# Prompt load phase: splitting the PSUM evacuation of the turned input rows between ScalarE and VectorE, with the squares and the TensorE turns reordered

A Trainium2 kernel in raw Bass, reviewed for correctness before it was run.

## The reference

~~~python
import jax, jax.numpy as jnp
from jax import lax
import numpy as np
D_MODEL = 1024
BATCH = 1
SEQ = 1024
DEPTH = 2
DEC_BATCH = 8
DEC_SEQ = 4
PAST_LEN = 256
PAGE_SIZE = 128
N_A_LAYERS = DEPTH // 2
N_B_LAYERS = DEPTH - N_A_LAYERS
SGU_CHUNK = 128
SGU_GROUPS = 8
SGU_GROUP_DIM = D_MODEL // SGU_GROUPS
N_HEADS = 16
HEAD_DIM = D_MODEL // N_HEADS
SB_BLOCK = 128
SB_BIAS_INIT = -8.0
D_FF = ((8 * D_MODEL // 3 + 255) // 256) * 256
NORM_EPS = 1e-6
kernel_name = 'yoco_sgu_stickbreaking_decode_step'
def rmsnorm(x, g):
    xf = x.astype(jnp.float32)
    r = lax.rsqrt(jnp.mean(xf * xf, axis=-1, keepdims=True) + NORM_EPS)
    return (xf * r).astype(x.dtype) * g
def swiglu(x, wg, wu, wd):
    return (jax.nn.silu(x @ wg) * (x @ wu)) @ wd
def sgu_mixer(xn, w_in, v_g, ws, bs, w_out, chunk_len):
    B, T, _ = xn.shape
    z = jax.nn.gelu(xn @ w_in, approximate=False)
    u, v = jnp.split(z, 2, axis=-1)
    v = rmsnorm(v, v_g)
    vc = v.reshape(B, T // chunk_len, chunk_len, SGU_GROUPS, SGU_GROUP_DIM)
    mask = jnp.tril(jnp.ones((chunk_len, chunk_len), dtype=bool))
    w = jnp.where(mask, ws[:, :chunk_len, :chunk_len], 0.0)
    s = jnp.einsum('gts,bnsgd->bntgd', w, vc) + bs[:, :chunk_len].T[None, None, :, :, None]
    y = (u * s.reshape(B, T, D_MODEL)) @ w_out
    return y, v
def stick_breaking(q, k, v, bias, q_pos, k_pos):
    z = jnp.einsum('bthd,bshd->bhts', q, k).astype(jnp.float32) * (HEAD_DIM ** -0.5) \
        + bias.astype(jnp.float32)[None, :, None, None]
    causal = k_pos[None, :] < q_pos[:, None]
    log_beta = jax.nn.log_sigmoid(z)
    log_rest = jnp.where(causal, jax.nn.log_sigmoid(-z), 0.0)
    after = lax.cumsum(log_rest, axis=3, reverse=True) - log_rest
    a = jnp.where(causal, jnp.exp(log_beta + after), 0.0)
    out = jnp.einsum('bhts,bshd->bthd', a, v.astype(jnp.float32))
    return out.astype(q.dtype)
def stick_breaking_prompt(q, k, v, bias):
    B, T, H, Dh = q.shape
    nb = T // SB_BLOCK
    qb = q.reshape(B, nb, SB_BLOCK, H, Dh).transpose(1, 0, 2, 3, 4)
    qpos = jnp.arange(T, dtype=jnp.int32).reshape(nb, SB_BLOCK)
    kpos = jnp.arange(T, dtype=jnp.int32)
    out = lax.map(lambda a: stick_breaking(a[0], k, v, bias, a[1], kpos), (qb, qpos))
    return out.transpose(1, 0, 2, 3, 4).reshape(B, T, H, Dh)
def shared_kv(h, kv_norm_g, w_k, w_v):
    B, T, _ = h.shape
    hn = rmsnorm(h, kv_norm_g)
    k = (hn @ w_k).reshape(B, T, N_HEADS, HEAD_DIM)
    v = (hn @ w_v).reshape(B, T, N_HEADS, HEAD_DIM)
    return k, v
def setup_inputs(seed: int = 0) -> dict:
    key = jax.random.key(seed)
    ks = jax.random.split(key, 24)
    n_pages = PAST_LEN // PAGE_SIZE
    n_used = DEC_BATCH * n_pages
    n_phys = (n_used * 5) // 4
    def w(k, shape, fan_in):
        return jax.random.normal(k, shape, jnp.float32) * (fan_in ** -0.5)
    def gain(k, shape):
        return 1.0 + 0.02 * jax.random.normal(k, shape, jnp.float32)
    perm = jax.random.permutation(ks[4], n_phys)[:n_used]
    page_table = perm.reshape(DEC_BATCH, n_pages).astype(jnp.int32)
    return {
        'x_prompt': jax.random.normal(ks[0], (BATCH, SEQ, D_MODEL), jnp.float32),
        'x_sample': jax.random.normal(ks[1], (DEC_BATCH, DEC_SEQ, D_MODEL), jnp.float32),
        'cache_k': jax.random.normal(ks[2], (n_phys, PAGE_SIZE, N_HEADS, HEAD_DIM), jnp.float32),
        'cache_v': jax.random.normal(ks[3], (n_phys, PAGE_SIZE, N_HEADS, HEAD_DIM), jnp.float32),
        'page_table': page_table,
        'norm_mix_g': gain(ks[5], (DEPTH, D_MODEL)),
        'a_w_in': w(ks[6], (N_A_LAYERS, D_MODEL, 2 * D_MODEL), D_MODEL),
        'a_v_g': gain(ks[7], (N_A_LAYERS, D_MODEL)),
        'a_ws': w(ks[8], (N_A_LAYERS, SGU_GROUPS, SGU_CHUNK, SGU_CHUNK), SGU_CHUNK),
        'a_bs': 1.0 + 0.02 * jax.random.normal(ks[9], (N_A_LAYERS, SGU_GROUPS, SGU_CHUNK), jnp.float32),
        'a_w_out': w(ks[10], (N_A_LAYERS, D_MODEL, D_MODEL), D_MODEL),
        'kv_norm_g': gain(ks[11], (D_MODEL,)),
        'w_k': w(ks[12], (D_MODEL, D_MODEL), D_MODEL),
        'w_v': w(ks[13], (D_MODEL, D_MODEL), D_MODEL),
        'b_w_q': w(ks[14], (N_B_LAYERS, D_MODEL, D_MODEL), D_MODEL),
        'b_sb_bias': SB_BIAS_INIT + 0.1 * jax.random.normal(ks[21], (N_B_LAYERS, N_HEADS), jnp.float32),
        'b_w_o': w(ks[15], (N_B_LAYERS, D_MODEL, D_MODEL), D_MODEL),
        'norm_ffn_g': gain(ks[16], (DEPTH, D_MODEL)),
        'w_gate': w(ks[17], (DEPTH, D_MODEL, D_FF), D_MODEL),
        'w_up': w(ks[18], (DEPTH, D_MODEL, D_FF), D_MODEL),
        'w_down': w(ks[19], (DEPTH, D_FF, D_MODEL), D_FF),
        'norm_final_g': gain(ks[20], (D_MODEL,)),
    }
def reference(x_prompt, x_sample, cache_k, cache_v, page_table, norm_mix_g, a_w_in, a_v_g, a_ws, a_bs,
              a_w_out, kv_norm_g, w_k, w_v, b_w_q, b_sb_bias, b_w_o, norm_ffn_g, w_gate, w_up, w_down,
              norm_final_g):
    B, T, _ = x_prompt.shape
    DB, L, _ = x_sample.shape
    past = page_table.shape[1] * cache_k.shape[1]
    h_p, h_s = x_prompt, x_sample
    sgu_states = []
    for layer in range(DEPTH):
        if layer < N_A_LAYERS:
            i = layer
            yp, _ = sgu_mixer(rmsnorm(h_p, norm_mix_g[layer]), a_w_in[i], a_v_g[i], a_ws[i], a_bs[i],
                              a_w_out[i], SGU_CHUNK)
            ys, v_rows = sgu_mixer(rmsnorm(h_s, norm_mix_g[layer]), a_w_in[i], a_v_g[i], a_ws[i], a_bs[i],
                                   a_w_out[i], L)
            sgu_states.append(v_rows)
        else:
            if layer == N_A_LAYERS:
                k_p, v_p = shared_kv(h_p, kv_norm_g, w_k, w_v)
                k_s, v_s = shared_kv(h_s, kv_norm_g, w_k, w_v)
                k_past = cache_k[page_table].reshape(DB, past, N_HEADS, HEAD_DIM)
                v_past = cache_v[page_table].reshape(DB, past, N_HEADS, HEAD_DIM)
                k_all = jnp.concatenate([k_past, k_s], axis=1)
                v_all = jnp.concatenate([v_past, v_s], axis=1)
                kpos_s = jnp.arange(past + L, dtype=jnp.int32)
                qpos_s = past + jnp.arange(L, dtype=jnp.int32)
            j = layer - N_A_LAYERS
            q_p = (rmsnorm(h_p, norm_mix_g[layer]) @ b_w_q[j]).reshape(B, T, N_HEADS, HEAD_DIM)
            yp = stick_breaking_prompt(q_p, k_p, v_p, b_sb_bias[j]).reshape(B, T, D_MODEL) @ b_w_o[j]
            q_s = (rmsnorm(h_s, norm_mix_g[layer]) @ b_w_q[j]).reshape(DB, L, N_HEADS, HEAD_DIM)
            ys = stick_breaking(q_s, k_all, v_all, b_sb_bias[j], qpos_s, kpos_s).reshape(DB, L, D_MODEL) @ b_w_o[j]
        h_p = h_p + yp
        h_s = h_s + ys
        h_p = h_p + swiglu(rmsnorm(h_p, norm_ffn_g[layer]), w_gate[layer], w_up[layer], w_down[layer])
        h_s = h_s + swiglu(rmsnorm(h_s, norm_ffn_g[layer]), w_gate[layer], w_up[layer], w_down[layer])
    y_prompt = rmsnorm(h_p, norm_final_g)
    y_sample = rmsnorm(h_s, norm_final_g)
    sgu_v_sample = jnp.stack(sgu_states, axis=0)
    return (y_prompt, y_sample, k_p, v_p, k_s, v_s, sgu_v_sample)
_drawn_inputs = setup_inputs
def setup_inputs(seed=0):
    import zlib
    import numpy as np
    out = dict(_drawn_inputs(seed))
    spreads = {}
    factors = {'cache_k': 6.479,
     'cache_v': 5.131,
     'a_v_g': 8.328,
     'a_bs': 4.701,
     'kv_norm_g': 7.724,
     'b_w_q': 4.004,
     'b_sb_bias': 8.0,
     'norm_ffn_g': 3.193,
     'norm_final_g': 8.565}
    for name, (base, spread) in spreads.items():
        noise = np.random.default_rng([zlib.crc32(name.encode()), seed]).standard_normal(out[name].shape)
        drawn = base * np.exp(spread * noise) if base else spread * noise
        out[name] = __import__('jax').numpy.asarray(drawn.astype(out[name].dtype))
    for name, factor in factors.items():
        out[name] = (out[name] * factor).astype(out[name].dtype)
    return out
~~~

## The kernel before

This version passed the check below.

Parts that the change does not touch are left out, as marked.

~~~python
from contextlib import ExitStack
import concourse.bass as bass
from concourse import mybir
P = 128
F32 = mybir.dt.float32
F32R = mybir.dt.float32r
BF16 = mybir.dt.bfloat16
I32 = mybir.dt.int32
ALU = mybir.AluOpType
ACT = mybir.ActivationFunctionType
D = 1024
KT = D // P
SEQ = 1024
DB, DL = 8, 4
RS = DB * DL
R = SEQ + RS
RT = SEQ // P
NC = 3
CH = R // NC
HEADS, HD = 16, 64
PAIRS = HEADS // 2
DFF = 2816
FT = DFF // P
FG = FT // 2
PAST, PAGE = 256, 128
PAGES = PAST // PAGE
EPS = 1e-6
TB = 512
SP_CAP = 40.0
MASKED = -float(2 ** 100)
Q_SGU, Q_WOUT = 0, 16
R_O = 3 * PAIRS
HALF = D // 2
JOBS = ([(R_O + n // 2, n % 2) for n in range(12)] + [(n // 2, n % 2) for n in range(2 * R_O)]
        + [(R_O + n // 2, n % 2) for n in range(12, 2 * KT)])
NJ = len(JOBS)
J_KQV = 12
# ... lines 38 to 41 left out
T_SGU = 0
T_WOUT = T_SGU + 3 * KT
T_FFN = [T_WOUT + KT, 0]
T_KQV = T_FFN[0] + KT * FG
T_O = T_KQV + 2
T_FFN[1] = T_O + KT
X_LOAD = 0
X_ROWS = 1
X_WS = X_ROWS + 2 * RT + 1
X_NORM = [3 + 2 * RT + 1]
X_NORM.append(X_NORM[0] + NC)
X_VT = X_NORM[1] + NC
X_NORM.append(X_VT + 3 * KT)
X_NORM.append(X_NORM[2] + NC)
X_KV = X_NORM[3] + NC
X_ATT = X_KV + 3
X_NORM.append(X_ATT + 10 * PAIRS - 3)
X_Y = X_NORM[4] + NC
# ... lines 60 to 71 left out
FREED = freed_by()
STEPS = [(b, j, max(0, P * j - TB * b)) for b in (1, 0) for j in range((b + 1) * TB // P - 1, -1, -1)]
NS = len(STEPS)
FIRST = [s for s in range(NS) if s == 0 or STEPS[s - 1][0] != STEPS[s][0]]
LAST = {b: max(s for s in range(NS) if STEPS[s][0] == b) for b in (0, 1)}
CARRY = [s for s in range(NS) if STEPS[s][1] > 0]
NCARRY = len(CARRY)
CW, CS = (384, 384, 288), (0, 384, 768)
CP = (384, 384, 256)
V_CHUNKS = (2, 1, 0)
V_PARTS = ((6, 8), (3, 6), (0, 3))
X_ORDER = [("c", 0), ("p", 0), ("v", 2), ("c", 1), ("p", 1), ("v", 1), ("c", 2), ("v", 0), ("p", 2), ("c", 3),
           ("k", 0), ("c", 4), ("p", 3), ("k", 1), ("c", 5), ("k", 2), ("c", 6), ("c", 7), ("c", 8)]
X_LAST = [("c", 0), ("p", 0), ("v", 2), ("c", 1), ("v", 1), ("p", 1), ("c", 2), ("p", 2), ("p", 3), ("v", 0),
          ("u", 0), ("u", 1), ("u", 2), ("u", 3), ("u", 4), ("u", 5), ("u", 6), ("u", 7), ("u", 8)]
AUX_ORDER = [x for x in X_ORDER if x[0] in "kpv"]
AUX_LAST = [x for x in X_LAST if x[0] in "kpv"]
NA = len(AUX_ORDER)
# ... lines 90 to 92 left out
U_TILES = (2, 1, 0)
U_K = 6
O_ORDER = (3, 0, 1, 2, 4, 5, 6, 7)
PG = 4
Y_ROWS = (P, P, P, P, P, P, P, P, RS)
Y_BLOCKS = ((0, 1, 2), (3, 4, 5), (6, 7, RT))
Y_AFTER = {}
# ... lines 100 to 103 left out
Y_LAST = {Y_BLOCKS[_c][_j]: (_c, 1, _j) for _c in range(NC) for _j in range(3)}
# ... lines 105 to 107 left out
HK = KT // 2
HW = HK * P
FP = FT // 2
NU = 2 * FP
RING = 7
UNIT_ORDER = (1, 6, 5, 7, 4, 2, 3)
OPENING = ((0, 1), (1, 1), (0, 4), (1, 4), (0, 2), (1, 2), (0, 5), (1, 5), (0, 6), (1, 6), (0, 7), (1, 7), (0, 3), (1, 3))
PARTS = list(OPENING) + [(u, m) for u in range(2, NU) for m in UNIT_ORDER]
PRODUCTS = (list(OPENING[:12]) + [(2, 1), (2, 6)] + list(OPENING[12:]) + [(2, m) for m in (5, 4, 2, 7, 3)]
            + [(u, m) for u in range(3, NU) for m in UNIT_ORDER])
NPR = len(PRODUCTS)
BANKS_OF = {(0, 1): 0, (0, 2): 0, (0, 6): 0, (0, 7): 0, (0, 4): 2, (0, 5): 2, (0, 3): 2,
            (1, 1): 1, (1, 2): 1, (1, 6): 1, (1, 7): 1, (1, 4): 3, (1, 5): 3, (1, 3): 3}
UNIT_BANKS = {1: 0, 2: 0, 6: 1, 7: 1, 5: 2, 3: 2, 4: 3}
# ... lines 122 to 127 left out
T_ORDER = [(0, 4), (1, 4), (0, 5), (1, 5), (0, 6), (1, 6), (0, 7), (1, 7)] + [(u, m) for u in range(2, NU) for m in (5, 6, 4, 7)]
def turned_sum(layer, u, m):
    return len(T_ORDER) * layer + T_ORDER.index((u, m)) + 1
EVACS = ([("c11", 0), ("c11", 1), ("t1", 0), ("t1", 1), ("t6", 0), ("t6", 1), ("t3", 0), ("t3", 1), ("c21", 1), ("c21", 0),
# ... lines 132 to 136 left out
S_STEPS = [(x, j) for x in ("s1u", "s2", "s3", "s4") for j in range(HK)]
def s_step_at(layer, x, j):
    return len(S_STEPS) * layer + S_STEPS.index((x, j)) + 1
N_STEPS = [("ratio", 0)] + [("q11", j) for j in range(HK)] + [("q12", j) for j in range(HK)] + [("r2", 0)]
def n_step_at(layer, x, j):
    return len(N_STEPS) * layer + N_STEPS.index((x, j)) + 1
S_ORDER = (1, 2, 3, 4)
def s_part_at(layer, x, j):
    return 4 * HK * layer + HK * S_ORDER.index(x) + j + 1
S_LOWS = [(x, j) for x in (1, 2, 3, 4) for j in range(HK)]
def s_low_at(layer, x, j):
    return 4 * HK * layer + S_LOWS.index((x, j)) + 1
S_PLACE = {3: 0, 4: 1, 1: 2, 2: 3}
SUM_PLACE = {3: 0, 4: 1, 1: 3}
J_NEAR = 36
# ... lines 152 to 161 left out
SC = DB * 2 * DL
# ... lines 163 to 166 left out
def yoco_step(nc, x_prompt, x_sample, cache_k, cache_v, page_table, norm_mix_g, a_w_in, a_v_g, a_ws, a_bs, a_w_out,
# ... lines 168 to 171 left out
    with ExitStack() as ctx:
        def sb(name, shape, dt=F32, where=ctx):
            return where.enter_context(nc.sbuf_tensor(name, shape, dt))
        def sem(name):
            return ctx.enter_context(nc.semaphore(name))
# ... lines 177 to 189 left out
        K_HI, K_LO, Q_HI, Q_LO = range(4)
# ... lines 191 to 301 left out
        A_HI, A_LO, S_HI, S_LO = (a_hi_0, a_hi_1), (a_lo_0, a_lo_1), (s_hi_0, s_hi_1), (s_lo_0, s_lo_1)
        t1_own = (t1_0, t1_1)
        ring_own, ring_last = (ring_0, ring_1), (ring_last_0, ring_last_1)
        A_PLAIN, S_PLAIN = (a_plain_0, a_plain_1), (s_plain_0, s_plain_1)
# ... lines 306 to 311 left out
        h_dram = nc.dram_tensor("h_kept", (KT, P, R), F32, kind="Internal").ap()
        hid_dram = nc.dram_tensor("hid_kept", (FT, P, R), F32, kind="Internal").ap()
        o_dram = nc.dram_tensor("o_kept", (PAIRS - 1, P, R), F32, kind="Internal").ap()
        kept_hi = nc.dram_tensor("kept_hi", (NJ // 2, P, D), F32, kind="Internal").ap()
        kept_lo = nc.dram_tensor("kept_lo", (NJ // 2, P, D), F32, kind="Internal").ap()
        ys_row = r_row[0:RS, 0:D]
        ps = ctx.enter_context(nc.psum_tensor("ps", [P, 6, TB], F32))
        aux = ctx.enter_context(nc.psum_tensor("aux", [P, 2, TB], F32))
# ... lines 320 to 335 left out
        tile_out = sem("tile_out")
        aux_done = sem("aux_done")
        aux_out = sem("aux_out")
        x_sq = sem("x_sq")
# ... lines 340 to 519 left out
        def _(sync):
# ... lines 521 to 669 left out
            def k_pages(p, rnd, turned=None):
                for n in range(PG * rnd, PG * rnd + PG):
                    load_page(ck2, p, n, k_page[:, n % (2 * PG), :], kp_in[rnd % 2],
                              aux_done if n == PG * rnd and turned is not None else None, turned)
            def v_pages(p, used=None):
                for n in range(DB * PAGES):
# ... lines 676 to 890 left out
        def _(pe):
# ... lines 892 to 916 left out
            def row_sums(event):
                pe.wait_ge(sq_added, KT * event)
                for c in range(NC):
                    x = X_NORM[event] + c
                    aux_free(x)
                    mm(aux[:, x % 2, 0:CH], neg_ones[:], scratch[:, c * CH:c * CH + CH],
                       start=True, stop=True).then_inc(aux_done, 1)
            def to_rows(src, x, par):
                for rnd in range(3):
                    aux_free(x + rnd)
                    bank = aux[:, (par + rnd) % 2, :]
                    if rnd < 2:
                        for c in range(4):
                            at = (4 * rnd + c) * P
                            last = nc.tensor.transpose(bank[:, c * P:c * P + P], src[:, at:at + P], ident[:])
                    else:
                        last = nc.tensor.transpose(bank[0:RS, 0:P], src[:, SEQ:R], ident[:])
                    last.then_inc(aux_done, 1)
            pe.wait_ge(pool_const, 3)
            pe.wait_ge(gain_in, 16 * 5)
            nc.tensor.transpose(aux[:, 0, 0:7 * KT], gain_rows[:], ident[0:7 * KT, 0:7 * KT]).then_inc(aux_done, 1)
            def rows_turned(r):
                pe.wait_ge(x_in_s[r], 16)
                for n in range(2):
                    x = X_ROWS + 2 * r + n
                    aux_free(x)
                    for c in range(4):
                        at = (4 * n + c) * P
                        last = nc.tensor.transpose(aux[:, x % 2, c * P:c * P + P], x_in[:, r, at:at + P], ident[:])
                    last.then_inc(aux_done, 1)
            def samples_turned():
                pe.wait_ge(x_in_s[RT], 16)
                x = X_ROWS + 2 * RT
                aux_free(x)
                for k in range(KT):
                    last = nc.tensor.transpose(aux[:, x % 2, k * RS:k * RS + RS], xs_in[:, k * P:k * P + P],
                                               ident[0:RS, 0:RS])
                last.then_inc(aux_done, 1)
            def gate_weights_turned():
                pe.wait_ge(ws_in_s, 16)
                for n in range(2):
                    x = X_WS + n
                    aux_free(x)
                    for c in range(4):
                        last = nc.tensor.transpose(aux[:, x % 2, c * P:c * P + P], ws_in[:, 4 * n + c, :], ident[:])
                    last.then_inc(aux_done, 1)
            near_in = (near_hi, near_lo)
            def first_tiles(t, c, half):
                pe.wait_ge(w_ready, Q_SGU + t + 1)
                pe.wait_ge(in_ready, (3, 6, 8)[c])
                hi, lo = slot(Q_SGU + t)
                for k in range(4 * half, 4 * half + 4):
                    ks = slice(k * P, k * P + P)
                    for n, (w, x) in enumerate(((hi, near_hi), (hi, near_lo), (lo, near_hi))):
                        last = mm(ps[:, 3 * t + c, 0:CH], w[:, ks], x[:, k, c * CH:c * CH + CH],
                                  start=(k == 0 and n == 0), stop=(k == KT - 1 and n == 2))
                if c == NC - 1 and half == 1:
                    last.then_inc(tile_done, 1)
            for r in range(4):
                rows_turned(r)
            first_tiles(0, 0, 0)
            rows_turned(4)
            first_tiles(0, 0, 1)
            rows_turned(5)
            first_tiles(1, 0, 0)
            rows_turned(6)
            first_tiles(1, 0, 1)
            rows_turned(7)
            samples_turned()
            for t in range(2):
                for half in range(2):
                    first_tiles(t, 1, half)
            gate_weights_turned()
            first_tiles(0, 2, 0)
            first_tiles(0, 2, 1)
            first_tiles(1, 2, 0)
            pe.wait_ge(diag_done, RT + 1)
            for rnd in range(NC):
                x = X_NORM[0] + rnd
                aux_free(x)
                for c in range(4 * rnd, min(4 * rnd + 4, RT)):
                    last = mm(aux[:, x % 2, (c % 4) * P:(c % 4) * P + P], neg_ones[:], x_diag[:, c, :], start=True, stop=True)
                if rnd == 2:
                    last = mm(aux[:, x % 2, 0:RS], neg_ones[0:RS, :], x_diag[0:RS, RT, 0:RS], start=True, stop=True)
                last.then_inc(aux_done, 1)
            first_tiles(1, 2, 1)
            for i in range(1, KT // 2):
                for c in range(2):
                    project(2 * i + c, c, Q_SGU + 2 * i + c, Q_SGU + c, source=near_in)
            project(8, 0, Q_SGU + 8, Q_SGU + 8, source=near_in)
            row_sums(1)
            project(9, 1, Q_SGU + 9, Q_SGU + 9, source=near_in)
            def v_to_rows(g, par):
                pe.wait_ge(v_normed, g + 1)
                to_rows(v_all[:, g, :], X_VT + 3 * g, (X_VT + 3 * par) % 2)
            def spatial(g, par, t, tpar):
                pe.wait_ge(aux_out, X_VT + 3 * g + 3)
                bank_free(t)
                out = ps[:, 3 * tpar:3 * tpar + 3, :].rearrange("p c j -> p (c j)")
                w, w32 = ws_t[:, ds(g, 1), :], ws_s[:, ds(g, 1), :]
                for c in range(RT):
                    mm(out[:, c * P:c * P + P], sgu_row[:, par, c, :], w.rearrange("p o t -> p (o t)"),
                       start=True, stop=True)
                mm(out[:, SEQ:R], sgu_row[0:RS, par, RT, :], w32.rearrange("p o t -> p (o t)"),
                   start=True, stop=True).then_inc(tile_done, 1)
            pe.wait_ge(ws_masked, 2)
            pe.wait_ge(ws_s_in, 16 * DB)
            for i in range(3):
                for c in range(2):
                    if i + c > 0:
                        v_to_rows(2 * i + c + 1, c + 1)
                    project(10 + 4 * i + 2 * c, 0, Q_SGU + 10 + 2 * i + c, Q_SGU + 10 + c, source=near_in)
                    if i + c == 0:
                        v_to_rows(0, 0)
                        v_to_rows(1, 1)
                    spatial(2 * i + c, c, 11 + 4 * i + 2 * c, 1)
            v_to_rows(7, 1)
            spatial(6, 0, 22, 0)
            spatial(7, 1, 23, 1)
            def projections(t0, q0, first_input, source):
                project(t0, 0, q0, q0, first_input, source)
                project(t0 + 1, 1, q0 + 1, q0 + 1, source=source)
                for i in range(1, KT // 2):
                    for c in range(2):
# ... lines 1041 to 1240 left out
            def turn_rows(bank, src, rnd):
                for n in range(3 if rnd < 2 else 2):
                    last = nc.tensor.transpose(bank[:, n * P:n * P + P], src[:, n * P:n * P + P], ident[:])
                if rnd == 2:
                    last = nc.tensor.transpose(bank[0:RS, 2 * P:3 * P], src[:, 2 * P:2 * P + RS], ident[:])
                last.then_inc(aux_done, 1)
            def sample_scores(p, c, rnd):
                pe.wait_ge(aux_out, aux_at(p, ("p", rnd), not isinstance(p, int) or p < PAIRS - 1) + 1)
# ... lines 1249 to 1258 left out
            def x_turn(p, c, item, more):
# ... lines 1260 to 1299 left out
                elif kind == "p":
                    pe.wait_ge(kp_in[r % 2], 16 * PG * (2 * p + r // 2 + 1))
                    for i in range(PG):
                        last = nc.tensor.transpose(xb[:, i * P:i * P + P], k_page[:, PG * (r % 2) + i, :], ident[:])
                    last.then_inc(aux_done, 1)
                else:
                    pe.wait_ge(chunk_out, 9 * p + (NC + r if kind == "k" else V_CHUNKS.index(r)) + 1)
# ... lines 1307 to 1519 left out
            pe.wait_ge(unit_out, NC * len(U_TILES))
            for i, n in enumerate(O_ORDER):
                if i == 0:
                    pe.wait_ge(slab_in[1], 32 * (R_O // 2 + 2))
                elif i == 1:
                    pe.wait_ge(slab_in[0], 32 * (R_O // 2 + 4))
                elif n > 3:
                    pe.wait_ge(slab_in[(n + 1) % 2], 32 * (R_O // 2 + (3 + (n - 4) // 2 if n % 2 == 0 else 5 + (n - 5) // 2)))
                slot_n = 1 if n in (3, 4, 6) else 0
                bank_free(T_O + i)
                out = ps[:, 3 * (i % 2):3 * (i % 2) + 3, :]
                hi, lo = w_hi[:, slot_n], w_lo[:, slot_n]
                first_k = U_K if n in U_TILES else 0
                for k in range(first_k, KT):
                    if i == 0:
                        pe.wait_ge(in_ready, 32 + k + 1)
                    at = k if n not in (1, 2) else (KT - U_K) * (n - 1) + k - U_K
                    ks = slice(at * P, at * P + P)
                    for m, (w, x) in enumerate(((hi, in_hi), (hi, in_lo), (lo, in_hi))):
                        for c in range(NC):
                            last = mm(out[:, c, 0:CH], w[:, ks], x[:, k, c * CH:c * CH + CH],
                                      start=(k == first_k and m == 0), stop=(k == KT - 1 and m == 2))
                last.then_inc(tile_done, 1)
            ffn(1, 4, T_O)
        @block.scalar
        def _(act):
            fn = nc.scalar.activation
            def squares(k, src, buf, src_sem, value):
                act.wait_ge(src_sem, value)
                if not isinstance(k, int) or k >= 2:
                    act.wait_ge(sq_added, k - 1)
                fn(buf, src, ACT.Square).then_inc(sq_done, 1)
            def rms(event):
                for c in range(NC):
                    x = X_NORM[event] + c
                    act.wait_ge(aux_done, x + 1)
                    fn(scratch[:, c * CH:c * CH + CH], aux[:, x % 2, 0:CH], ACT.Sqrt, bias=eps[:, 0:1],
                       scale=-1.0 / D).then_inc(aux_out, 1)
            def rows_out(x, par, dst):
                for rnd in range(3):
                    act.wait_ge(aux_done, x + rnd + 1)
                    bank = aux[:, (par + rnd) % 2, :]
                    if rnd < 2:
                        nc.scalar.copy(dst[:, 4 * rnd:4 * rnd + 4, :],
                                       bank.rearrange("p (c m) -> p c m", c=4)).then_inc(aux_out, 1)
                    else:
                        nc.scalar.copy(dst[0:RS, RT, :], bank[0:RS, 0:P]).then_inc(aux_out, 1)
            def high(src, slot_k, dst=in_hi, gain=None):
                if gain is None:
                    nc.scalar.copy(dst[:, slot_k, :], src).then_inc(hi_done, 1)
                else:
                    col = KT * gain + slot_k
                    nc.scalar.mul(dst[:, slot_k, :], src, gains[:, col:col + 1]).then_inc(hi_done, 1)
            act.wait_ge(aux_done, 1)
            nc.scalar.copy(gains[:], aux[:, 0, 0:7 * KT]).then_inc(aux_out, 1)
            def part_cast(r):
                act.wait_ge(aux_out, X_ROWS + 2 * r + 2 if r < RT - 1 else X_WS)
                cols = slice(r * P, r * P + P if r < RT - 1 else R)
                nc.scalar.copy(near_hi[:, :, cols], h[:, :, cols]).then_inc(hi_done, 1)
            for r in range(RT):
                act.wait_ge(x_in_s[r], 16)
                if r >= 2:
                    act.wait_ge(x_sq, r - 1)
                fn(load_sq[:, r % 2, 0:D], x_in[:, r, :], ACT.Square, accum_out=r_col[:, r:r + 1]).then_inc(x_sq, 1)
                if r < RT - 1:
                    part_cast(r)
            act.wait_ge(x_in_s[RT], 16)
            act.wait_ge(x_sq, RT - 1)
            fn(load_sq[0:RS, 0, 0:D], xs_in[:], ACT.Square, accum_out=r_col[0:RS, RT:RT + 1]).then_inc(x_sq, 1)
            part_cast(RT - 1)
            act.wait_ge(x_sq, RT + 1)
            fn(r_col[:], r_col[:], ACT.Sqrt, bias=eps[:, 0:1], scale=1.0 / D).then_inc(x_root, 1)
            for n in range(2):
                act.wait_ge(aux_done, X_WS + n + 1)
                nc.scalar.copy(ws_t[:, 4 * n:4 * n + 4, :],
                               aux[:, (X_WS + n) % 2, :].rearrange("p (c m) -> p c m", c=4)).then_inc(aux_out, 1)
            for rnd in range(NC):
                x = X_NORM[0] + rnd
                act.wait_ge(aux_done, x + 1)
                w = min(TB, R - TB * rnd)
                nc.scalar.mul(r_row[:, TB * rnd:TB * rnd + w], aux[:, x % 2, 0:w], -1.0).then_inc(aux_out, 1)
            for n in range(KT):
                act.wait_ge(tile_out, n + 1)
                fn(v_all[:, n, :], ev[:, n % 2, :], ACT.Gelu).then_inc(v_act, 1)
                squares(n, v_all[:, n, :], ev[:, n % 2, :], v_act, n + 1)
            def gelu_u(g, par, t):
                act.wait_ge(tile_out, t + 1)
                if not isinstance(g, int) or g >= 2:
                    act.wait_ge(y_ready, g - 1)
                fn(u_t[:, par, :], ev[:, par, :], ACT.Gelu).then_inc(u_act, 1)
            gelu_u(0, 0, 8)
            rms(1)
            gelu_u(1, 1, 9)
            def v_rows_out(g, par, turn, done_t):
                if done_t is not None:
                    act.wait_ge(tile_done, done_t)
                    act.wait_ge(sgu_out[par], 16 * turn)
                rows_out(X_VT + 3 * g, (X_VT + 3 * par) % 2, sgu_row[:, par])
                act.wait_ge(aux_out, X_VT + 3 * g + 3)
                act.dma_start(sgu2[:, ds(g * P, P)], sgu_row[0:RS, par, RT, :]).then_inc(sgu_out[par], 16)
            v_rows_out(0, 0, 0, None)
            v_rows_out(1, 1, 0, None)
            v_rows_out(2, 0, 1, 12)
            gelu_u(2, 0, 10)
            v_rows_out(3, 1, 1, 14)
            gelu_u(3, 1, 12)
            for i in range(0, 2):
                for c in range(2):
                    v_rows_out(4 + 2 * i + c, c, 2 + i, 16 + 4 * i + 2 * c)
                    gelu_u(4 + 2 * i + c, c, 14 + 4 * i + 2 * c)
            for g in range(KT):
                act.wait_ge(y_ready, g + 1)
                if g == 0:
                    act.wait_ge(tile_done, tile_of_gate(KT - 1)[0] + 1)
                high(v_all[:, g, :], g, near_hi)
            def residual(t0, k0, buf, last_t, gain=None, dst=in_hi, order=range(KT)):
                act.wait_ge(tile_done, last_t)
                for i, n in enumerate(order):
                    squares(k0 + i, h[:, n, :], buf(i), tile_out, t0 + i + 1)
                    high(h[:, n, :], n, dst, gain)
            for n in range(2):
                act.wait_ge(sgu_out[n], 16 * KT // 2)
            act.wait_ge(in_ready, 2 * KT)
            def parted(layer, k0, gain, t):
                act.wait_ge(tile_done, t)
# ... lines 1645 to 1671 left out
            def part_high(layer, u, m):
# ... lines 1673 to 1680 left out
                if PARTS.index((u, m)) >= RING:
                    act.wait_ge(mult_done, ring_free(layer, u, m))
                nc.scalar.copy(hi, src).then_inc(part_hi, 1)
            def p1_copy(layer, u):
                dst = (t1_own[layer][:], s_sum(layer, 3, HK - 1))[u]
                act.wait_ge(mult_done, made(layer, u, 1))
                nc.scalar.copy(halved(dst), ps[:, 2 * u:2 * u + 2, 0:QC]).then_inc(p1_copied, 1)
            def p4_copy(layer, u):
                act.wait_ge(h_kept[HK + 1 + 2 * u], 16 * (1 + 2 * layer))
                act.wait_ge(in_ready, a_ready(layer, HK + 1 + 2 * u))
                act.wait_ge(mult_done, made(layer, u, 4))
                src = (ps[:, 4:6, 0:QC], aux[:, 0:2, 0:QC])[u]
                nc.scalar.copy(halved(gate_of(1 + 2 * u)), src).then_inc(p4_copied, 1)
            def s_high(layer, x, j):
                act.wait_ge(s_step, s_step_at(layer, {1: "s1u", 2: "s2", 3: "s3", 4: "s4"}[x], j))
                src = s_sum(layer, 4 if x == 2 else x, j)
                nc.scalar.copy(s_parts(layer, x)[0][:, j, :], src).then_inc(s_hi_done, 1)
            def silu(layer, p):
                act.wait_ge(rescaled, 2 * (FP * layer + p) + 1)
                gate = h[:, HK:KT, H2:R]
                fn(gate, gate, ACT.Silu).then_inc(silu_done, 1)
            def hid_high(layer, i):
# ... lines 1703 to 1705 left out
                else:
                    act.wait_ge(tile_done, T_FFN[layer] + KT * (i - 1))
                nc.scalar.copy(flat(S_HI[layer][:, 2 + i % 2]), hid_stage(layer, i)).then_inc(hid_hi_done, 1)
            def wd_high(layer, i):
                v = NU + i
# ... lines 1711 to 1715 left out
                raws = raw_of(layer, v)
                nc.scalar.copy(wd_parts(layer, i, 0)[0], raws[0])
                nc.scalar.copy(wd_parts(layer, i, 1)[0], raws[1]).then_inc(wd_hi_done, 1)
            parted(0, 8, G_FFN0, T_WOUT)
            def y_parts():
# ... lines 1721 to 1831 left out
            def rows_copied(bank, rnd, dst, x):
                act.wait_ge(aux_done, x + 1)
                if rnd < 2:
                    nc.scalar.copy(dst, bank[:, 0:3 * P].rearrange("p (c m) -> p c m", c=3)).then_inc(aux_out, 1)
                else:
                    nc.scalar.copy(dst[:, 0:2, :], bank[:, 0:2 * P].rearrange("p (c m) -> p c m", c=2))
                    nc.scalar.copy(dst[0:RS, 2, :], bank[0:RS, 2 * P:3 * P]).then_inc(aux_out, 1)
            def k_high(p, c, r):
                n, chunk = divmod(r, NC)
                act.wait_ge(chunk_out, 9 * p + NC + r + 1)
                if not isinstance(p, int) or p > 0:
                    act.wait_ge(z_done, NS * p)
                nc.scalar.copy(kq[:, 1 - c, (K_HI, Q_HI)[n], CS[chunk]:CS[chunk] + CP[chunk]],
                               staged[:, chunk].rearrange("p c m -> p (c m)")[:, 0:CP[chunk]]).then_inc(kq_hi, 1)
            def turned(p, c, item, more):
                kind, r = item
                x = aux_at(p, item, more)
                if kind == "p":
                    if r >= 2 or not isinstance(p, int) or p > 0:
                        act.wait_ge(s_scored, 4 * p + r - 1)
                    act.wait_ge(aux_done, x + 1)
                    nc.scalar.copy(k_page_t[:, r % 2], xb.rearrange("p (c m) -> p c m", c=4)).then_inc(aux_out, 1)
                elif kind == "k":
                    act.wait_ge(k_out, 32 + 64 * p + 16 * r)
# ... lines 1856 to 1873 left out
            def v_high(p, part, more):
# ... lines 1875 to 1878 left out
                act.wait_ge(aux_out, aux_at(p, ("v", V_CHUNKS[part]), more) + 1)
                nc.scalar.copy(v_part[:, j0:j1, 0:4:3, :], v_row[:, j0:j1, :].rearrange("p c (e d) -> p c e d", e=2))\
                    .then_inc(v_hi_done, 1)
            def crossed(p, b):
# ... lines 1883 to 1887 left out
                cols = slice(TB * b, TB * b + TB)
                nc.scalar.copy(o_t[0:HD, cols], ps[HD:P, 4, :])
                nc.scalar.copy(o_t[HD:P, cols], ps[0:HD, 5, :]).then_inc(o_crossed, 1)
            def sample_log(p):
                act.wait_ge(s_m, p + 1)
# ... lines 1893 to 1898 left out
            def sample_rows(p):
                act.wait_ge(s_pv, p + 1)
                nc.scalar.copy(s_row[:], aux[:, 1, 2 * P:4 * P].rearrange("p (h d) -> p h d", h=2)).then_inc(s_rows, 1)
            def o_high(n):
                if n < PAIRS - 2:
# ... lines 1904 to 2063 left out
            def split_first(t, n, src):
                act.wait_ge(tile_out, T_KQV + t + 1)
                nc.scalar.copy(kq[:, 0, n, :], src[:, 0:SEQ]).then_inc(kq_hi, 3)
            for n in range(KT):
                act.wait_ge(h_kept[n], 32)
            split_first(0, K_HI, k_first)
            for rnd in range(3):
                rows_copied(aux[:, (X_KV + rnd) % 2, :], rnd, k_row_first[:, 3 * rnd:3 * rnd + 3, :], X_KV + rnd)
            act.wait_ge(aux_out, X_KV + 3)
            write_rows(0, k_row_first, kp2, ks2, k_out)
            split_first(1, Q_HI, q_first)
            nc.scalar.preload_act_table_set("natural_log_exp_and_others")
            act.wait_ge(kq_ready, 6)
            pair(0, 0, past=False)
            for p in range(1, PAIRS - 1):
                pair(p, p % 2)
            last_pair(PAIRS - 1, 1)
            act.wait_ge(o_out, 2 * PAIRS)
            act.wait_ge(s_out, PAIRS)
            high(o_t[:], KT - 1)
            act.wait_ge(k_out, 32 + 64 * (PAIRS - 1))
            act.wait_ge(v_out, 32 * PAIRS)
            parted(1, 24, G_FFN1, T_O)
            ffn(1, 4, G_FFN1)
        @block.vector
        def _(dve):
            vec = nc.vector
            def low(k, src, slot_k, hi=in_hi, lo=in_lo, gain=None):
                dve.wait_ge(hi_done, k + 1)
                if gain is None:
                    vec.tensor_tensor(lo[:, slot_k, :], src, as32(hi[:, slot_k, :]), ALU.subtract)\
                        .then_inc(in_ready, 1)
                else:
                    col = KT * gain + slot_k
                    vec.scalar_tensor_tensor(lo[:, slot_k, :], src, gains[:, col:col + 1], as32(hi[:, slot_k, :]),
                                             ALU.mult, ALU.subtract).then_inc(in_ready, 1)
            def add_squares(k, buf, first):
                dve.wait_ge(sq_done, k + 1)
                if first:
                    vec.tensor_copy(scratch[:], buf).then_inc(sq_added, 1)
                else:
                    dve.wait_ge(sq_added, k)
                    vec.tensor_tensor(scratch[:], scratch[:], buf, ALU.add).then_inc(sq_added, 1)
            def row_scale(event, dst):
                dve.wait_ge(aux_out, X_NORM[event] + NC)
                vec.reciprocal(dst[:], scratch[:]).then_inc(r_done, 1)
                dve.wait_ge(r_done, event + 1)
            def scaled_out(t, par, dst):
                dve.wait_ge(tile_done, t + 1)
                vec.tensor_tensor(chunks(dst), ps[:, 3 * par:3 * par + 3, 0:CH], chunks(r_row[:]), ALU.mult)\
                    .then_inc(tile_out, 1)
            dve.wait_ge(pool_const, 3)
            dve.wait_ge(aux_out, 1)
            def part_low(r):
                dve.wait_ge(hi_done, r + 1)
                cols = slice(r * P, r * P + P if r < RT - 1 else R)
                vec.tensor_tensor(near_lo[:, :, cols], h[:, :, cols], as32(near_hi[:, :, cols]), ALU.subtract)\
                    .then_inc(in_ready, 1)
            for r in range(RT):
                for n in range(2):
                    x = X_ROWS + 2 * r + n
                    dve.wait_ge(aux_done, x + 1)
                    vec.tensor_copy(h[:, 4 * n:4 * n + 4, r * P:r * P + P],
                                    aux[:, x % 2, :].rearrange("p (c m) -> p c m", c=4)).then_inc(aux_out, 1)
                if r > 0:
                    dve.wait_ge(aux_out, X_ROWS + 2 * r)
                    part_low(r - 1)
            x = X_ROWS + 2 * RT
            dve.wait_ge(aux_done, x + 1)
            vec.tensor_copy(h[:, :, SEQ:R], aux[:, x % 2, 0:KT * RS].rearrange("p (k m) -> p k m", k=KT))\
                .then_inc(aux_out, 1)
            dve.wait_ge(aux_out, X_WS)
            part_low(RT - 1)
            dve.wait_ge(x_root, 1)
            vec.reciprocal(r_col[:], r_col[:]).then_inc(r_done, 1)
            dve.wait_ge(r_done, 1)
            for c in range(RT + 1):
                vec.tensor_scalar(x_diag[:, c, :], ident[:], r_col[:, c:c + 1], None, ALU.mult).then_inc(diag_done, 1)
            dve.wait_ge(aux_out, X_NORM[0] + NC)
            for n in range(2):
                scaled_out(n, n, ev[:, n, :])
                add_squares(n, ev[:, n, :], n == 0)
            for i in range(1, KT // 2):
                for c in range(2):
                    scaled_out(2 * i + c, c, ev[:, c, :])
                    add_squares(2 * i + c, ev[:, c, :], False)
            scaled_out(8, 0, ev[:, 0, :])
            row_scale(1, r_v)
            for g in range(KT):
                vec.scalar_tensor_tensor(v_all[:, g, :], v_all[:, g, :], gains[:, KT * G_V + g:KT * G_V + g + 1],
                                         r_v[:], ALU.mult, ALU.mult).then_inc(v_normed, 1)
            scaled_out(9, 1, ev[:, 1, :])
            dve.wait_ge(const_in, 32)
            def gated(g, par, t, tpar):
                dve.wait_ge(tile_done, t + 1)
                s = ps[:, 3 * tpar:3 * tpar + 3, :].rearrange("p c j -> p (c j)")
                vg = v_all[:, ds(g, 1), :].rearrange("p o r -> p (o r)")
                bg = bs_b[:, ds(g, 1), :]
                vec.tensor_tensor(vg[:, 0:SEQ].rearrange("p (c t) -> p c t", t=P),
                                  s[:, 0:SEQ].rearrange("p (c t) -> p c t", t=P),
                                  bg.to_broadcast([P, RT, P]), ALU.add).then_inc(s_added, 1)
                vec.tensor_tensor(vg[:, SEQ:R].rearrange("p (b t) -> p b t", t=DL),
                                  s[:, SEQ:R].rearrange("p (b t) -> p b t", t=DL),
                                  bg[:, :, 0:DL].to_broadcast([P, DB, DL]), ALU.add).then_inc(tile_out, 1)
                dve.wait_ge(tile_out, t + 1)
                dve.wait_ge(s_added, g + 1)
                dve.wait_ge(u_act, g + 1)
                vec.tensor_tensor(vg, vg, u_t[:, par, :], ALU.mult).then_inc(y_ready, 1)
            for i in range(0, 3):
                for c in range(2):
                    dve.wait_ge(u_act, 2 * i + c + 1)
                    scaled_out(10 + 4 * i + 2 * c, 0, ev[:, c, :])
                    gated(2 * i + c, c, 11 + 4 * i + 2 * c, 1)
            gated(6, 0, 22, 0)
            for g in range(KT):
                if g == 4:
                    gated(7, 1, 23, 1)
                low(8 + g, v_all[:, g, :], g, near_hi, near_lo)
            def residual(t0, k0, buf, first_in, gain=None, dst=(in_hi, in_lo), h_from=None, order=range(KT)):
                for i, n in enumerate(order):
                    if h_from is not None:
# ... lines 2185 to 2589 left out
            def chunk_evicted(p, c, r, more):
# ... lines 2591 to 2595 left out
                elif n == 1:
                    dve.wait_ge(aux_done, aux_at(p, ("v", chunk), more) + 1)
                else:
                    dve.wait_ge(aux_done, aux_at(p, ("k", chunk), more) + 1)
                    dve.wait_ge(kq_ready, 6 * (p + 1) + chunk + 1)
                w = CW[chunk]
# ... lines 2602 to 2899 left out
_INS = ['x_prompt', 'x_sample', 'cache_k', 'cache_v', 'page_table', 'norm_mix_g', 'a_w_in', 'a_v_g', 'a_ws', 'a_bs',
        'a_w_out', 'kv_norm_g', 'w_k', 'w_v', 'b_w_q', 'b_sb_bias', 'b_w_o', 'norm_ffn_g', 'w_gate', 'w_up',
        'w_down', 'norm_final_g']
_OUTS = [(1, SEQ, D), (DB, DL, D), (1, SEQ, HEADS, HD), (1, SEQ, HEADS, HD), (DB, DL, HEADS, HD),
         (DB, DL, HEADS, HD), (1, DB, DL, D)]
def kernel(**inputs):
# ... lines 2906 to 2910 left out
    for name in _INS:
        a = _np.ascontiguousarray(inputs[name])
        arrays[f"in_{name}_dram"] = a
        args.append(nc.dram_tensor(f"in_{name}_dram", a.shape, mybir.dt.from_np(a.dtype), kind="ExternalInput").ap())
    for i, shape in enumerate(_OUTS):
        args.append(nc.dram_tensor(f"out_{i}_dram", shape, F32, kind="ExternalOutput").ap())
# ... lines 2917 to 2920 left out
~~~

## The change

At the start of the kernel, TensorE turns the input rows into feature-major layout through the two `aux` banks. Previously VectorE alone copied both halves of every row block into `h`. The change gives the second half of each block to ScalarE (`half_copied`), moves the row squares three blocks later on ScalarE, and makes TensorE turn rows and samples earlier between the first weight tiles. The aim is a shorter load phase, with casts and first matmuls starting sooner.

~~~diff
--- before.py
+++ after.py
@@ -971,19 +971,18 @@
                         last = mm(ps[:, 3 * t + c, 0:CH], w[:, ks], x[:, k, c * CH:c * CH + CH],
                                   start=(k == 0 and n == 0), stop=(k == KT - 1 and n == 2))
                 if c == NC - 1 and half == 1:
                     last.then_inc(tile_done, 1)
-            for r in range(4):
+            for r in range(5):
                 rows_turned(r)
             first_tiles(0, 0, 0)
-            rows_turned(4)
+            rows_turned(5)
             first_tiles(0, 0, 1)
-            rows_turned(5)
+            rows_turned(6)
+            rows_turned(7)
             first_tiles(1, 0, 0)
-            rows_turned(6)
+            samples_turned()
             first_tiles(1, 0, 1)
-            rows_turned(7)
-            samples_turned()
             for t in range(2):
                 for half in range(2):
                     first_tiles(t, 1, half)
             gate_weights_turned()
@@ -1571,23 +1570,35 @@
                     col = KT * gain + slot_k
                     nc.scalar.mul(dst[:, slot_k, :], src, gains[:, col:col + 1]).then_inc(hi_done, 1)
             act.wait_ge(aux_done, 1)
             nc.scalar.copy(gains[:], aux[:, 0, 0:7 * KT]).then_inc(aux_out, 1)
+            def half_copied(r):
+                x = X_ROWS + 2 * r + 1
+                act.wait_ge(aux_done, x + 1)
+                act.wait_ge(aux_out, x)
+                nc.scalar.copy(h[:, 4:8, r * P:r * P + P],
+                               aux[:, x % 2, :].rearrange("p (c m) -> p c m", c=4)).then_inc(aux_out, 1)
             def part_cast(r):
                 act.wait_ge(aux_out, X_ROWS + 2 * r + 2 if r < RT - 1 else X_WS)
                 cols = slice(r * P, r * P + P if r < RT - 1 else R)
                 nc.scalar.copy(near_hi[:, :, cols], h[:, :, cols]).then_inc(hi_done, 1)
-            for r in range(RT):
+            def squared(r):
                 act.wait_ge(x_in_s[r], 16)
                 if r >= 2:
                     act.wait_ge(x_sq, r - 1)
                 fn(load_sq[:, r % 2, 0:D], x_in[:, r, :], ACT.Square, accum_out=r_col[:, r:r + 1]).then_inc(x_sq, 1)
+            for r in range(RT):
+                half_copied(r)
                 if r < RT - 1:
                     part_cast(r)
+                if r >= 3:
+                    squared(r - 3)
             act.wait_ge(x_in_s[RT], 16)
+            part_cast(RT - 1)
+            for r in range(RT - 3, RT):
+                squared(r)
             act.wait_ge(x_sq, RT - 1)
             fn(load_sq[0:RS, 0, 0:D], xs_in[:], ACT.Square, accum_out=r_col[0:RS, RT:RT + 1]).then_inc(x_sq, 1)
-            part_cast(RT - 1)
             act.wait_ge(x_sq, RT + 1)
             fn(r_col[:], r_col[:], ACT.Sqrt, bias=eps[:, 0:1], scale=1.0 / D).then_inc(x_root, 1)
             for n in range(2):
                 act.wait_ge(aux_done, X_WS + n + 1)
@@ -2119,15 +2130,14 @@
                 cols = slice(r * P, r * P + P if r < RT - 1 else R)
                 vec.tensor_tensor(near_lo[:, :, cols], h[:, :, cols], as32(near_hi[:, :, cols]), ALU.subtract)\
                     .then_inc(in_ready, 1)
             for r in range(RT):
-                for n in range(2):
-                    x = X_ROWS + 2 * r + n
-                    dve.wait_ge(aux_done, x + 1)
-                    vec.tensor_copy(h[:, 4 * n:4 * n + 4, r * P:r * P + P],
-                                    aux[:, x % 2, :].rearrange("p (c m) -> p c m", c=4)).then_inc(aux_out, 1)
+                x = X_ROWS + 2 * r
+                dve.wait_ge(aux_done, x + 1)
+                dve.wait_ge(aux_out, x)
+                vec.tensor_copy(h[:, 0:4, r * P:r * P + P],
+                                aux[:, x % 2, :].rearrange("p (c m) -> p c m", c=4)).then_inc(aux_out, 1)
                 if r > 0:
-                    dve.wait_ge(aux_out, X_ROWS + 2 * r)
                     part_low(r - 1)
             x = X_ROWS + 2 * RT
             dve.wait_ge(aux_done, x + 1)
             vec.tensor_copy(h[:, :, SEQ:R], aux[:, x % 2, 0:KT * RS].rearrange("p (k m) -> p k m", k=KT))\
~~~

## The check

The check is the build for the chip, then a run in the instruction-level simulator with its race detector on. The run must end, and the outputs must be finite and agree with the reference within bounds. The ways it can end:

A. it passes
B. a data race: two accesses to the same memory (SBUF, PSUM or DRAM) that nothing orders, a PSUM bank conflict among them
C. a semaphore race: a wait that different increments can meet, or an increment or clear that is not ordered with a wait and can change what the wait sees
D. deadlock or hang: instructions wait on each other for ever, whether the build finds the cycle, the simulator stops, or the run times out
E. NaN or inf turns up in an output or on the way
F. wrong values: finite, but they differ from the reference by more than the check allows
G. a read of memory that was never written or still holds another tile's data, or an access out of bounds
H. the build refuses the kernel: no space, an operand or instruction that the hardware rules do not allow, or a check of the builder such as low-precision accumulation
I. the chip stops the program with an error

## The review, before the run

**Numbering.** `RT = 8` and `X_ROWS = 1`, so row block r uses x = 1+2r in bank 1 and x = 2+2r in bank 0. The samples use x = 17 in bank 1, and `X_WS = 18` is bank 0 again. `aux_free` is not shown. With two banks it must wait for the evacuation of x-2, which is `aux_out >= x-1`. The review rests on that reading.

**Row loop, `aux_out`.** VectorE takes odd x behind `dve.wait_ge(aux_out, x)`. ScalarE takes even x behind `act.wait_ge(aux_out, x)`. Each increment for x = 1..16 therefore follows all earlier ones, so the count names a definite set of evacuations. Safe.

**`h` halves and casts.** `part_cast(r)` waits for `X_ROWS + 2 * r + 2`, which covers both halves. For r = 7 it waits for 18, meaning all of x = 0..17. `part_low(r)` waits for `hi_done`, which follows that cast. The halves written by the two engines are disjoint. Safe.

**Counts.** `hi_done` and `in_ready` still reach 8. `x_sq` still reaches 9, in the order 0..7 and then the samples. `load_sq` reuse stays guarded by `x_sq >= r-1`. Safe.

**Deadlock.** `first_tiles(0, 0, 0)` needs `in_ready >= 3`, which is `part_low(2)` in VectorE trip r = 3. Blocks 0..4 are already turned by then. `part_cast(7)` needs x = 17, which TensorE issues after `first_tiles(1, 0, 0)`; that needs only `w_ready >= 2` and again `in_ready >= 3`. No cycle is visible.

**Late squares.** `x_in` is now read after `part_cast(7)`. Anything that takes `in_ready >= 8` as a sign that `x_in` is free would race. The visible later users go through `x_root`; the queue code that loads data is not shown. Small risk.

**Numerics.** The fp32 copies, transposes and accumulation order are equivalent. `first_tiles` keeps its start and stop flags, and the `ps` banks stay separate from `aux`. Safe.

**The sample copy deserves the least trust.** After the loop, VectorE does `x = X_ROWS + 2 * RT`, `dve.wait_ge(aux_done, x + 1)`, then the copy with `.then_inc(aux_out, 1)`. There is no `dve.wait_ge(aux_out, x)` here. Earlier, VectorE itself had evacuated x = 16 just before, so program order was enough. Now x = 16 belongs to ScalarE, in `half_copied(7)`.

Possible indirect orderings, closed in turn:
- `aux_done >= 18` follows TensorE's `aux_free(17)`, which needs only `aux_out >= 16`, that is x = 0..15.
- VectorE's last `part_low(6)` needs `hi_done >= 7`. ScalarE raises that before `squared(3)` and `half_copied(7)`.
- `first_tiles(1, 0, 0)` adds only `w_ready >= 2` and `in_ready >= 3`.

None of these orders x = 17 after x = 16. ScalarE still has a 1024-element square and a 512-element copy to run, while VectorE has a 1024-element subtraction and a 256-element copy. Either can finish first.

The wait that suffers is in `gate_weights_turned()`: `aux_free(18)` is `aux_out >= 17`, meant to say that bank 0 (x = 16) has been read. From 16, the step to 17 can come from ScalarE's x = 16 or from VectorE's x = 17. If VectorE's comes first, TensorE may write bank 0 while ScalarE still reads it. The Trainium skill's page "PSUM — Partial Sum Buffer" calls such an overlap of one bank and quadrant a collision.

The tiles before the gate weights ask only for `w_ready >= 2` and `in_ready >= 6`, the latter being `part_low(5)`, so they do not order x = 16 either. In real time those matmuls probably give ScalarE long enough, so values would likely be right. A detector that follows orderings should still object to the semaphore, before or instead of the bank access.

The waits for 18 are sound, since they need both increments. A `dve.wait_ge(aux_out, x)` before the sample copy would restore the order.

A 0.17, B 0.11, C 0.66, D 0.03, E 0.005, F 0.01, G 0.005, H 0.005, I 0.005.

Forecast: C.

## The result

The version failed with a semaphore race.

~~~text
SemaphoreRace: PE (I-6598) waits for semaphore $128 aux_out >= 17, which can be met by Activation (I-25851) (incremented it to 17) and also by DVE (I-29373) (incremented it to 18): on hardware the wait may pass after either.
~~~

## The repair

A later version passed the same check. Against the failing version:

~~~diff
--- before.py
+++ after.py
@@ -2134,18 +2134,19 @@
                 x = X_ROWS + 2 * r
                 dve.wait_ge(aux_done, x + 1)
                 dve.wait_ge(aux_out, x)
                 vec.tensor_copy(h[:, 0:4, r * P:r * P + P],
                                 aux[:, x % 2, :].rearrange("p (c m) -> p c m", c=4)).then_inc(aux_out, 1)
                 if r > 0:
                     part_low(r - 1)
             x = X_ROWS + 2 * RT
             dve.wait_ge(aux_done, x + 1)
+            dve.wait_ge(aux_out, x)
             vec.tensor_copy(h[:, :, SEQ:R], aux[:, x % 2, 0:KT * RS].rearrange("p (k m) -> p k m", k=KT))\
                 .then_inc(aux_out, 1)
             dve.wait_ge(aux_out, X_WS)
             part_low(RT - 1)
             dve.wait_ge(x_root, 1)
             vec.reciprocal(r_col[:], r_col[:]).then_inc(r_done, 1)
             dve.wait_ge(r_done, 1)
             for c in range(RT + 1):
                 vec.tensor_scalar(x_diag[:, c, :], ident[:], r_col[:, c:c + 1], None, ALU.mult).then_inc(diag_done, 1)
~~~

## Why

**What the semaphore counts.** `aux_out` counts evacuations of the two `aux` banks. The copy into `gains` is evacuation 0. Row block r is x = 1+2r and x = 2+2r, so the eight blocks take x = 1..16. The samples are x = `X_ROWS + 2 * RT` = 17. A wait for value n is meant to say that evacuations 0..n-1 are done, which holds only if no later evacuation raises the count before one of these has.

**What the change broke.** Before it, VectorE made every copy from x = 1 to x = 17, so its own program order kept the increments in sequence. After it, even x belongs to ScalarE. Inside the row loops the order is rebuilt by `act.wait_ge(aux_out, x)` and `dve.wait_ge(aux_out, x)`. The sample copy after VectorE's loop got no such line. It still waits only for `dve.wait_ge(aux_done, x + 1)`.

**Why nothing else orders it.** The evacuation just before it, x = 16, is ScalarE's `half_copied(7)`.
- On `aux_free`'s two-bank reading, TensorE may write x = 17 once `aux_out` is 16. That proves x = 0..15 only.
- VectorE's `part_low(6)` needs `hi_done` at 7. ScalarE raises that in trip 6, before `half_copied(7)`.

**How the message arises.** With x = 0..15 done, the count is 16. The two remaining copies, on two engines, are unordered, and whichever comes first makes it 17. In this run Activation made it 17 and DVE made it 18, which is the intended order. PE waits for 17. By count this is `aux_free(X_WS)`, x = 18, in `gate_weights_turned()`: it must know that bank 0, last used by x = 16, has been read. Had DVE come first, the same wait could have passed with bank 0 still unread. That is the "may pass after either" of the tool.

**The repair.** Its one new line is `dve.wait_ge(aux_out, x)` before the sample copy, with x = 17. VectorE now starts that copy only after ScalarE has raised the count to 17. The step to 17 can then come only from x = 16, and the step to 18 only from x = 17. This cures the ordering and does not merely quiet the check. It adds no cycle, because `half_copied(7)` waits for `aux_done` at 17 and `aux_out` at 16, neither of which depends on the sample copy.

**What has nothing to do with it.** The repair leaves the rest of the change alone: the earlier turns on TensorE, the later `squared` calls, the moved `part_cast(RT - 1)` and the removed wait before `part_low(r - 1)`. The repaired version passed with them. `dve.wait_ge(aux_out, X_WS)` was sound all along, since 18 needs both increments.

**What is not settled.** The body of `aux_free` is left out. Tying PE's wait to x = 18 rests on the value 17 and on the two-bank scheme. No run shows the copies in the reverse order.

## On a chip

Harm is possible but looks unlikely: if VectorE's copy finished first, TensorE could write `aux` bank 0 while ScalarE still read it, which the PSUM page says raises an error and mostly gives the reader wrong data. Between the sample turns and the gate-weight turns, however, the code has TensorE issue five `first_tiles` calls of 12 matmuls each, so ScalarE's copy would have to be very late. This rests on that page and on the code's order; no chip run is shown.

## The review in hindsight

The review named the letter, the missing line, the wait that suffers and the two engines. The tool message agrees on the letter, the value 17 waited for by PE and the two engines; the repair adds the line that the review named. The deciding step was to ask what had ordered the sample copy before the change: "Earlier, VectorE itself had evacuated x = 16 just before, so program order was enough. Now x = 16 belongs to ScalarE". It then closed the indirect paths with numbers: `aux_free(17)` proves only x = 0..15, and `hi_done` at 7 comes before `half_copied(7)`.

One step holds as a statement about orderings but is loose as one about timing. "Either can finish first" compares only the work on ScalarE and VectorE. It leaves out that TensorE turns the samples after `first_tiles(1, 0, 0)`, that is, 12 matmuls after it turns x = 16. That favours ScalarE, and in the run ScalarE did come first. The forecast did not need the claim, because a missing ordering is enough for the detector.

The small doubt about reading `x_in` later did not come true: the repaired version keeps the late squares and passed.

## What to carry to other kernels

When work that raises one counting semaphore is split from one engine to two, program order no longer keeps the increments in sequence. List every increment with its engine, and wherever neighbours differ, look for a wait that orders the later after the earlier. Include the copies just before and just after the edited loop, since unchanged lines there may have relied on the old owner. A run that happens to produce the right order does not clear the wait.
